# Reordering of the router, position and gate-bias stages in the software-pipelined mixer-output loop on TensorE and VectorE

A Trainium2 kernel in raw Bass, reviewed for correctness before it was run.

## The reference

~~~python
import jax, jax.numpy as jnp
from jax import lax
import numpy as np
D_MODEL = 1024
BATCH = 1
SEQ = 1024
DEPTH = 1
HEAD_DIM = 64
N_Q_HEADS = 8
N_KV_HEADS = 2
Q_PER_KV = N_Q_HEADS // N_KV_HEADS
ATTN_WIDTH = N_Q_HEADS * HEAD_DIM
KV_WIDTH = N_KV_HEADS * HEAD_DIM
WINDOW = 128
ATTN_BLOCK = WINDOW
CONV_WIDTH = D_MODEL // 2
CONV_KERNEL = 31
MIX_WIDTH = ATTN_WIDTH + CONV_WIDTH
IN_WIDTH = ATTN_WIDTH + 2 * KV_WIDTH + 2 * CONV_WIDTH
N_EXPERTS = 32
TOP_K = 4
D_EXPERT = D_MODEL
SWIGLU_LIMIT = 7.0
SWIGLU_ALPHA = 1.702
EXPERT_BLOCK = 128
RMS_EPS = 1e-5
LN_EPS = 1e-5
kernel_name = "hymba_conformer_swa_sink_moe"
def rms_norm(x, g):
    xf = x.astype(jnp.float32)
    y = xf * lax.rsqrt(jnp.mean(xf * xf, axis=-1, keepdims=True) + RMS_EPS)
    return (y * g.astype(jnp.float32)).astype(x.dtype)
def layer_norm(x, g, b):
    xf = x.astype(jnp.float32)
    mu = jnp.mean(xf, axis=-1, keepdims=True)
    xc = xf - mu
    y = xc * lax.rsqrt(jnp.mean(xc * xc, axis=-1, keepdims=True) + LN_EPS)
    return (y * g.astype(jnp.float32) + b.astype(jnp.float32)).astype(x.dtype)
def sliding_window_attention_with_sinks(q, k, v, sinks):
    b, s, _ = q.shape
    L = ATTN_BLOCK
    nb = s // L
    q = q.reshape(b, nb, L, N_KV_HEADS, Q_PER_KV, HEAD_DIM)
    k = k.reshape(b, nb, L, N_KV_HEADS, HEAD_DIM)
    v = v.reshape(b, nb, L, N_KV_HEADS, HEAD_DIM)
    def band(t):
        prev = jnp.concatenate([jnp.zeros_like(t[:, :1]), t[:, :-1]], axis=1)
        return jnp.concatenate([prev, t], axis=2)
    kb, vb = band(k), band(v)
    scores = jnp.einsum('bnqhgd,bnkhd->bnhgqk', q, kb).astype(jnp.float32) * (HEAD_DIM ** -0.5)
    blk = jnp.arange(nb)[:, None, None]
    q_pos = blk * L + jnp.arange(L)[None, :, None]
    k_pos = (blk - 1) * L + jnp.arange(2 * L)[None, None, :]
    valid = (k_pos <= q_pos) & (q_pos - k_pos < WINDOW) & (k_pos >= 0)
    scores = jnp.where(valid[None, :, None, None], scores, -jnp.inf)
    sink = sinks.astype(jnp.float32).reshape(1, 1, N_KV_HEADS, Q_PER_KV, 1, 1)
    sink = jnp.broadcast_to(sink, scores.shape[:-1] + (1,))
    probs = jax.nn.softmax(jnp.concatenate([scores, sink], axis=-1), axis=-1)[..., :-1]
    out = jnp.einsum('bnhgqk,bnkhd->bnqhgd', probs.astype(v.dtype), vb)
    return out.reshape(b, s, ATTN_WIDTH)
def conformer_conv(a, gate, w_dw, b_dw, ln_g, ln_b):
    u = a * jax.nn.sigmoid(gate)
    u = lax.conv_general_dilated(
        u, w_dw[:, None, :].astype(u.dtype), window_strides=(1,),
        padding=[(CONV_KERNEL - 1, 0)],
        dimension_numbers=('NWC', 'WIO', 'NWC'),
        feature_group_count=CONV_WIDTH) + b_dw
    u = layer_norm(u, ln_g, ln_b)
    return jax.nn.silu(u)
def moe_ffn(h, w_router, b_router, w1, b1, w2, b2):
    bsz, s, d = h.shape
    t = bsz * s
    xt = h.reshape(t, d)
    logits = (xt @ w_router + b_router).astype(jnp.float32)
    top_val, top_idx = lax.top_k(logits, TOP_K)
    gates = jax.nn.softmax(top_val, axis=-1)
    n_assign = t * TOP_K
    e_flat = top_idx.reshape(n_assign).astype(jnp.int32)
    tok_flat = jnp.arange(n_assign, dtype=jnp.int32) // TOP_K
    g_flat = gates.reshape(n_assign)
    order = jnp.argsort(e_flat, stable=True)
    e_s, tok_s, g_s = e_flat[order], tok_flat[order], g_flat[order]
    counts = jnp.bincount(e_flat, length=N_EXPERTS).astype(jnp.int32)
    starts = jnp.cumsum(counts) - counts
    padded = (counts + EXPERT_BLOCK - 1) // EXPERT_BLOCK * EXPERT_BLOCK
    pad_end = jnp.cumsum(padded)
    pad_start = pad_end - padded
    dest = pad_start[e_s] + (jnp.arange(n_assign, dtype=jnp.int32) - starts[e_s])
    n_blocks = (n_assign + EXPERT_BLOCK - 1) // EXPERT_BLOCK + N_EXPERTS
    n_rows = n_blocks * EXPERT_BLOCK
    row_tok = jnp.full((n_rows,), t, jnp.int32).at[dest].set(tok_s)
    row_gate = jnp.zeros((n_rows,), jnp.float32).at[dest].set(g_s)
    block_start = jnp.arange(n_blocks, dtype=jnp.int32) * EXPERT_BLOCK
    block_expert = jnp.minimum(jnp.searchsorted(pad_end, block_start, side='right'),
                               N_EXPERTS - 1).astype(jnp.int32)
    x_pad = jnp.concatenate([xt, jnp.zeros((1, d), xt.dtype)], axis=0)
    x_rows = x_pad[row_tok].reshape(n_blocks, EXPERT_BLOCK, d)
    def expert_block(args):
        xb, e = args
        hh = (xb @ w1[e] + b1[e]).reshape(EXPERT_BLOCK, D_EXPERT, 2)
        x_glu = jnp.minimum(hh[..., 0], SWIGLU_LIMIT)
        x_lin = jnp.clip(hh[..., 1], -SWIGLU_LIMIT, SWIGLU_LIMIT)
        act = x_glu * jax.nn.sigmoid(SWIGLU_ALPHA * x_glu) * (x_lin + 1)
        return act @ w2[e] + b2[e]
    y_rows = lax.map(expert_block, (x_rows, block_expert)).reshape(n_rows, d)
    y_rows = y_rows * row_gate[:, None].astype(y_rows.dtype)
    y = jax.ops.segment_sum(y_rows, row_tok, num_segments=t + 1)[:t]
    return y.reshape(bsz, s, d)
def setup_inputs(seed: int = 0) -> dict:
    key = jax.random.key(seed)
    ks = jax.random.split(key, 24)
    f32 = jnp.float32
    def nrm(k, shape, scale):
        return jax.random.normal(k, shape, f32) * scale
    L = DEPTH
    return {
        "x": nrm(ks[0], (BATCH, SEQ, D_MODEL), 1.0),
        "g_mix": 1.0 + nrm(ks[1], (L, D_MODEL), 0.02),
        "w_in": nrm(ks[2], (L, D_MODEL, IN_WIDTH), D_MODEL ** -0.5),
        "b_in": nrm(ks[3], (L, IN_WIDTH), 0.02),
        "sinks": nrm(ks[4], (L, N_Q_HEADS), 0.5),
        "w_dw": nrm(ks[5], (L, CONV_KERNEL, CONV_WIDTH), CONV_KERNEL ** -0.5),
        "b_dw": nrm(ks[6], (L, CONV_WIDTH), 0.02),
        "ln_g": 1.0 + nrm(ks[7], (L, CONV_WIDTH), 0.02),
        "ln_b": nrm(ks[8], (L, CONV_WIDTH), 0.02),
        "g_attn_out": 1.0 + nrm(ks[9], (L, ATTN_WIDTH), 0.02),
        "g_conv_out": 1.0 + nrm(ks[10], (L, CONV_WIDTH), 0.02),
        "w_out": nrm(ks[11], (L, MIX_WIDTH, D_MODEL), MIX_WIDTH ** -0.5),
        "b_out": nrm(ks[12], (L, D_MODEL), 0.02),
        "g_ffn": 1.0 + nrm(ks[13], (L, D_MODEL), 0.02),
        "w_router": nrm(ks[14], (L, D_MODEL, N_EXPERTS), D_MODEL ** -0.5),
        "b_router": nrm(ks[15], (L, N_EXPERTS), 0.01),
        "w1": nrm(ks[16], (L, N_EXPERTS, D_MODEL, 2 * D_EXPERT), D_MODEL ** -0.5),
        "b1": nrm(ks[17], (L, N_EXPERTS, 2 * D_EXPERT), 0.02),
        "w2": nrm(ks[18], (L, N_EXPERTS, D_EXPERT, D_MODEL), D_EXPERT ** -0.5),
        "b2": nrm(ks[19], (L, N_EXPERTS, D_MODEL), 0.02),
        "g_final": 1.0 + nrm(ks[20], (D_MODEL,), 0.02),
    }
def reference(x, g_mix, w_in, b_in, sinks, w_dw, b_dw, ln_g, ln_b, g_attn_out, g_conv_out,
              w_out, b_out, g_ffn, w_router, b_router, w1, b1, w2, b2, g_final):
    split_at = [ATTN_WIDTH, ATTN_WIDTH + KV_WIDTH, ATTN_WIDTH + 2 * KV_WIDTH,
                ATTN_WIDTH + 2 * KV_WIDTH + CONV_WIDTH]
    for l in range(DEPTH):
        u = rms_norm(x, g_mix[l])
        proj = u @ w_in[l] + b_in[l]
        q, k, v, conv_a, conv_gate = jnp.split(proj, split_at, axis=-1)
        attn = sliding_window_attention_with_sinks(q, k, v, sinks[l])
        conv = conformer_conv(conv_a, conv_gate, w_dw[l], b_dw[l], ln_g[l], ln_b[l])
        mixed = jnp.concatenate([rms_norm(attn, g_attn_out[l]),
                                 rms_norm(conv, g_conv_out[l])], axis=-1)
        x = x + (mixed @ w_out[l] + b_out[l])
        x = x + moe_ffn(rms_norm(x, g_ffn[l]), w_router[l], b_router[l],
                        w1[l], b1[l], w2[l], b2[l])
    return rms_norm(x, g_final)
_drawn_inputs = setup_inputs
def setup_inputs(seed=0):
    import zlib
    import numpy as np
    out = dict(_drawn_inputs(seed))
    spreads = {}
    factors = {'sinks': 4.76, 'b_router': 2.713, 'b1': 6.849, 'b2': 7.955, 'g_final': 2.95}
    for name, (base, spread) in spreads.items():
        noise = np.random.default_rng([zlib.crc32(name.encode()), seed]).standard_normal(out[name].shape)
        drawn = base * np.exp(spread * noise) if base else spread * noise
        out[name] = __import__('jax').numpy.asarray(drawn.astype(out[name].dtype))
    for name, factor in factors.items():
        out[name] = (out[name] * factor).astype(out[name].dtype)
    return out
~~~

## The kernel before

This version passed the check below.

Parts that the change does not touch are left out, as marked.

~~~python
import concourse.bass as bass
from concourse import mybir
from contextlib import ExitStack
F32 = mybir.dt.float32
F16 = mybir.dt.float16
BF16 = mybir.dt.bfloat16
U32 = mybir.dt.uint32
I32 = mybir.dt.int32
ALU = mybir.AluOpType
ACT = mybir.ActivationFunctionType
AXX = mybir.AxisListType.X
P = 128
SEQ = 1024
D = 1024
T = SEQ // P
KC = D // P
HEADS, KV, HD = 8, 2, 64
GROUP = HEADS // KV
CW = 512
CT = CW // P
TAPS = 31
NE, TOPK = 32, 4
HALF = 512
UNIT = KC * HALF
KV_UNIT = KC * 256
RING = 3
RAW_SLOT, RAW_BACK = (0, 1, 2, 3, 4, 2), (6, 6, 3, 6, 6, 3)
MIX_UNITS = 6
W1_UNITS, W2_UNITS = 4, 2
ITEM_UNITS = W1_UNITS + W2_UNITS
ITEM_ROWS = 256
WIDTHS = (64, 96, 128, 144, 160, 176, 192, 208, 224, 240, 256)
ITEMS = NE + SEQ * TOPK // ITEM_ROWS
EXTRA = ITEMS - NE
DVE_TOKENS = 704
PARTS = 3
GLU_EVERY = 22
XR = 6
FEW = 16
SPARE = ITEM_ROWS
DVE_SPLIT = 2560
W_SCALE, X_SCALE = 64.0, 16.0
Z_SCALE = W_SCALE * X_SCALE
LIMIT, ALPHA = 7.0, 1.702
EPS = 1e-5
SCORE_SCALE = HD ** -0.5
OUT_SCALE = X_SCALE * D ** 0.5
PARAMS = {}
# ... lines 49 to 53 left out
N_PARAMS = _at
CONSTS = {}
# ... lines 56 to 61 left out
N_CONSTS = _at
def hymba_layer_kernel(nc, x, w_units, w_kv, params, rows, b_v, b_router, w_router, b1, b2, consts, table0, zeros, out):
    h_rows = nc.dram_tensor("h_rows", (SEQ + SPARE, D), F32, kind="Internal").ap()
    y_rows = nc.dram_tensor("y_rows", (SEQ + SPARE, D), F32, kind="Internal").ap()
    table = nc.dram_tensor("slot_table", (NE * SEQ, 2), U32, kind="Internal").ap()
    ctx = ExitStack()
    with ctx:
        def sem(name):
            return ctx.enter_context(nc.semaphore(name))
        raw = ctx.enter_context(nc.sbuf_tensor("raw", [P, RING, UNIT], F32))
        whi = ctx.enter_context(nc.sbuf_tensor("whi", [P, RING, UNIT], F16))
        wlo = ctx.enter_context(nc.sbuf_tensor("wlo", [P, RING, UNIT], F16))
        KB = 256
        arena = ctx.enter_context(nc.sbuf_tensor("arena", [P, 111 * KB + 192], F32))
        ps = ctx.enter_context(nc.psum_tensor("ps", [P, 8, HALF], F32))
# ... lines 77 to 89 left out
        A, B, C, DD, G, E, K = 0, 32 * KB, 56 * KB, 65 * KB, 81 * KB, 93 * KB, 101 * KB
# ... lines 91 to 195 left out
        W_LAST = 3 * ITEMS
# ... lines 197 to 289 left out
        CLIPPED, MADE, SPLIT = (4, 11, 19, 27), (7, 15, 23, 31), (12, 20, 28, 32)
        items_flat = items.rearrange("p a b -> p (a b)")
        N_CONST_DMAS = 16 * 4
# ... lines 293 to 405 left out
        def _(e):
# ... lines 407 to 465 left out
            def probs_t(n):
                b = n // KV
                e.wait_ge(pn_p, 4 * (n + 1))
                if n >= 1:
                    e.wait_ge(pta, n)
                    e.wait_ge(ptd, n)
                for kb in range(0 if b else 1, 2):
                    for j in range(GROUP):
                        last = e.transpose(ps[:, 4 + kb, j * P:(j + 1) * P],
                                           prob[:, n % 2, j, kb * P:(kb + 1) * P], cs["ident"])
                last.then_inc(pt_pe, 1)
            def heads_t(n):
                b, g = n // KV, n % KV
                e.wait_ge(pta, n + 1)
                e.wait_ge(ptd, n + 1)
                if n == 0:
                    e.wait_ge(ve_d, 2)
                else:
                    e.wait_ge(og_a, n)
                first = 0 if b else 1
                for kb in range(first, 2):
                    last = e.matmul(ps[g * HD:(g + 1) * HD, 6, :], v_sb[:, b - 1 + kb, g * HD:(g + 1) * HD],
                                    prob_t[:, kb, :], start=(kb == first), stop=(kb == 1))
                last.then_inc(ot_pe, 1)
            e.wait_ge(tap_d, CT * TAPS)
            e.wait_ge(tap_p, CT * TAPS)
            e.wait_ge(ev_d, 10)
            for h in range(2):
                channel_mean(7 - h, conv[:, :, h * HALF:(h + 1) * HALF], mean_pe)
            scores(0)
            scores(1)
            for h in range(2):
                e.wait_ge(vsq_a, CT * (h + 1))
                channel_mean(7 - h, sq, var_pe)
            def branch_meansq(i):
                e.wait_ge(csq_a, CT * (i + 1))
                e.wait_ge(*((ve_d, 1) if i == 0 else (mse_d, i)))
                channel_mean(7, sq, ms_pe)
            for n in range(2 * T):
                probs_t(n)
                if n + 2 < 2 * T:
                    scores(n + 2)
                heads_t(n)
                if n in (2, 5, 9):
                    branch_meansq((2, 5, 9).index(n))
            def out_half(t, half):
                slot = (4 + half) % RING
                if t == 0:
                    wait_split(e, 4 + half)
                    e.wait_ge(mlo_p, 3 * CT)
                    e.wait_ge(exp_a, 5 * 2 * T)
                if t == T // 2:
                    e.wait_ge(mlo_p, 4 * CT)
                if t >= 2 and half == 0:
                    e.wait_ge(x2_d, t - 1)
                toks = slice(t * P, (t + 1) * P)
                for c in range(2 * CT):
                    at = c * HALF
                    last = product(ps[:, 2 * (t % 2) + half, :], mix_hi[:, c, toks], mix_lo[:, c, toks],
                                   whi[:, slot, at:at + HALF], wlo[:, slot, at:at + HALF], c == 0, c == 2 * CT - 1)
                last.then_inc(out_pe, 1)
            def parts_t(row_pair, bank):
                for part in range(2):
                    to = ps[:, bank + part, :].bitcast(F16)
                    for k in range(KC):
                        last = e.transpose(to[:, k * P:(k + 1) * P], row_pair[:, part * D + k * P:part * D + (k + 1) * P], ident_h)
                return last
            def h_t(t):
                e.wait_ge(hl_d, t + 1)
                if t == 0:
                    e.wait_ge(pta, 2 * T)
                    e.wait_ge(ptd, 2 * T)
                else:
                    e.wait_ge(htl, t)
                    e.wait_ge(hth, t)
                last = parts_t(h_pair[:, t % 2, :], 4)
                last.then_inc(tr_pe, 1)
            def router(t):
                e.wait_ge(htl, t + 1)
                e.wait_ge(hth, t + 1)
                if t == 0:
                    e.wait_ge(og_a, 2 * T)
                    e.wait_ge(b1_t, 1)
                else:
                    e.wait_ge(rc, t)
                for k in range(KC):
                    last = product(ps[:, 6, 0:NE], ht_hi[:, k, :], ht_lo[:, k, :], wr_hi[:, k, :], wr_lo[:, k, :],
                                   k == 0, k == KC - 1)
                last.then_inc(rt_pe, 1)
            def positions(t):
                e.wait_ge(ra, 11 * (t + 1))
                for s in range(t):
                    e.matmul(ps[:, 6, NE:2 * NE], ones_b, mb[:, s, :], start=(s == 0), stop=False)
                e.matmul(ps[:, 6, NE:2 * NE], before_b, mb[:, t, :], start=(t == 0), stop=True)
                e.transpose(ps[0:NE, 6, P:2 * P], gates_g, cs["ident"]).then_inc(gt_pe, 1)
            def gate_bias(t, half):
                e.wait_ge(rc, t + 1)
                if t == 0 and half == 0:
                    e.wait_ge(mse_d, 4)
                elif half or t:
                    e.wait_ge(acc_d, 2 * t + half)
                if t == T - 1 and half == 0:
                    e.wait_ge(items_ready, 1)
                e.matmul(ps[:, 7, :], gt_sb[0:NE, :], b2_sb[0:NE, half * HALF:(half + 1) * HALF],
                         start=True, stop=True).then_inc(gb_pe, 1)
            def count_items():
                e.wait_ge(rc, T)
                e.wait_ge(acc_d, 2 * (T - 1))
                for t in range(T):
                    last = e.matmul(ps[0:NE, 6, 2 * P:2 * P + 1], mb[:, t, :], ones_b[:, 0:1], start=(t == 0), stop=(t == T - 1))
                last.then_inc(cnt_pe, 1)
                e.wait_ge(it_d, 4)
                e.matmul(ps[0:NE, 6, 2 * P + 2:2 * P + 3], cs["before"][0:NE, 0:NE], xe[0:NE, :], start=True, stop=True).then_inc(st_pe, 1)
                e.wait_ge(it_d, 18)
                e.matmul(ps[0:1, 7, 0:4 * ITEMS], cs["ones"][0:NE, 0:1], itm[0:NE, :, :].rearrange("p a b -> p (a b)"),
                         start=True, stop=True).then_inc(row_pe, 1)
            for t in range(T + 3):
                if t == T + 2:
                    count_items()
                if t < T:
                    out_half(t, 0)
                if t == 0:
                    branch_meansq(3)
                if t == 1:
                    e.wait_ge(r_in, 32)
                if 1 <= t <= T:
                    h_t(t - 1)
                if 2 <= t <= T + 1:
                    positions(t - 2)
                if 3 <= t:
                    gate_bias(t - 3, 0)
                if t < T:
                    out_half(t, 1)
                if 3 <= t:
                    gate_bias(t - 3, 1)
                if 1 <= t <= T:
                    router(t - 1)
            def rows_t(block, banks):
                return parts_t(xg_pair[:, block, :], banks)
            def transpose_rows(i, n):
                e.wait_ge(xg_in[0], i * 16 + 32)
                e.wait_ge(xg_in[1], i * 16 + 32)
                e.wait_ge(dch, i * 32 + (DCH0 + CLIPPED[2]))
                with e.If(n > P):
                    rows_t(1, 0)
                rows_t(0, 6).then_inc(t_done, 1)
            def up(u, width):
                slot, pair = u % RING, 2 * (u % 2)
                for tile in range(4):
                    for k in range(KC):
                        at = k * HALF + tile * P
                        last = product(ps[:, pair + tile // 2, (tile % 2) * ITEM_ROWS:(tile % 2) * ITEM_ROWS + width],
                                       whi[:, slot, at:at + P], wlo[:, slot, at:at + P],
                                       xt_hi[:, k, 0:width], xt_lo[:, k, 0:width], k == 0, k == KC - 1)
                last.then_inc(used, 1)
            def all_up(i, width):
                for u in range(W1_UNITS):
                    e.wait_ge(lo_dve, i * ITEM_UNITS + (MIX_UNITS + u + 1))
                    e.wait_ge(lo_pool, i * ITEM_UNITS + (MIX_UNITS + u + 1))
                    if u >= 2:
                        e.wait_ge(dch, i * 32 + (DCH0 + CLIPPED[u - 2]))
                    up(u, width)
            def by_width(n, widths, body):
                if len(widths) == 1:
                    body(widths[0])
                    return
                mid = len(widths) // 2
                with e.If(n <= widths[mid - 1]):
                    by_width(n, widths[:mid], body)
                    e.nop()
                with e.Else():
                    by_width(n, widths[mid:], body)
                    e.nop()
            def down(half, blk, first, last_k):
                slot = (W1_UNITS + half) % RING
                for k in range(first, last_k):
                    at = k * HALF
                    toks = slice(blk * P, (blk + 1) * P)
                    last = product(ps[:, 4 + 2 * half + blk, :], act_hi[:, k, toks], act_lo[:, k, toks],
                                   whi[:, slot, at:at + HALF], wlo[:, slot, at:at + HALF], k == 0, k == KC - 1)
                return last
            def item(i, n_last):
                n = e.value_load(items_flat[0:1, bass.ds(i + 2 * ITEMS, 1)], min_val=0, max_val=ITEM_ROWS)
                e.wait_ge(xt_ready, i + 1)
                by_width(n, WIDTHS, lambda w: all_up(i, w))
                if not n_last:
                    n_next = e.value_load(items_flat[0:1, bass.ds(i + (2 * ITEMS + 1), 1)], min_val=0, max_val=ITEM_ROWS)
                    transpose_rows(i, n_next)
                for half in range(W2_UNITS):
                    e.wait_ge(lo_dve, i * ITEM_UNITS + (MIX_UNITS + W1_UNITS + half + 1))
                    e.wait_ge(lo_pool, i * ITEM_UNITS + (MIX_UNITS + W1_UNITS + half + 1))
                    if half == 0:
                        e.wait_ge(dch, i * 32 + (DCH0 + SPLIT[2]))
                    elif not n_last:
                        e.wait_ge(xt_ready, i + 2)
                    with e.If(n > P):
                        down(half, 1, 0, KC - 2)
                    down(half, 0, 0, KC - 2)
                    if half == 0:
                        e.wait_ge(dch, i * 32 + (DCH0 + SPLIT[3]))
                    with e.If(n > P):
                        down(half, 1, KC - 2, KC)
                    down(half, 0, KC - 2, KC).then_inc(used, 1)
            e.wait_ge(items_ready, 1)
            last_item = e.value_load(items_flat[0:1, W_LAST:W_LAST + 1], min_val=NE - 1, max_val=ITEMS - 1)
            e.wait_ge(xg_in[0], 16)
            e.wait_ge(xg_in[1], 16)
            e.wait_ge(dch, DCH0)
            rows_t(1, 0)
            rows_t(0, 4).then_inc(t_done, 1)
            with e.Fori(0, last_item) as i:
                item(i, False)
            item(last_item, True)
        @block.scalar
        def _(e):
            act_engine[0] = e
            for t in range(T + 1):
                if t < T:
                    e.wait_ge(xin[t % XR], 16 * (t // XR + 1))
                    if t >= 4:
                        e.wait_ge(x_sq, t - 3)
                    e.activation(conv[:, t % 4, :], x_in[:, t % XR, :], ACT.Square,
                                 accum_out=ss1[:, t:t + 1]).then_inc(x_sq, 1)
                if t >= 1:
                    e.wait_ge(x_tr, t)
                    src = ps[:, 2 * ((t - 1) % 2):2 * ((t - 1) % 2) + 2, :].rearrange("p a (k c) -> p (a k) c", c=P)
                    e.activation(u_hi[:, :, (t - 1) * P:t * P], src, ACT.Copy).then_inc(u_hd, 1)
            for u in range(3):
                mixer_split(e, u)
            products = [(c, k) for c in range(CT) for k in range(1, TAPS)]
            def tap_products(ms):
                for m in ms:
                    c, k = products[m]
                    if k == 1:
                        e.wait_ge(ev_d, 2 * c + 2)
                    if m == 0:
                        e.wait_ge(setup, 5)
                    if m >= PARTS:
                        before = products[m - PARTS]
                        e.wait_ge(tap_p, before[0] * TAPS + before[1] + 1)
                    e.activation(tap_part[:, m % PARTS, :], cu[c][:, DVE_TOKENS + k:SEQ + k], ACT.Copy,
                                 scale=par["w_dw"][:, c * TAPS + k:c * TAPS + k + 1]).then_inc(tap_m, 1)
            for n in range(26):
                e.wait_ge(proj, n + 1)
                bank = ps[:, 4 + n % 4, :]
                half = n % 2
                if n < 16 and n % 4 < 2:
                    gi = n // 4 * 2 + half
                    if gi >= 2:
                        e.wait_ge(ev_d, gi - 1)
                    e.activation(sg[:, gi % 2, :], bank, ACT.Sigmoid, scale=1.0 / Z_SCALE,
                                 bias=par["b_gate"][:, n // 4:n // 4 + 1]).then_inc(ev_a, 1)
                elif n >= 16:
                    j = n // 2 - 8
                    if n < 24:
                        e.activation(q_t[:, j, half * HALF:(half + 1) * HALF], bank, ACT.Identity, scale=1.0 / Z_SCALE,
                                     bias=par["b_q"][:, j:j + 1]).then_inc(ev_a, 1)
# ... lines 723 to 869 left out
        def _(e):
# ... lines 871 to 984 left out
                e.wait_ge(den_d, n + 1)
                e.reciprocal(rden[:, n % 2, :], rden[:, n % 2, :]).then_inc(rden_d, 1)
            denominators(0)
            for n in range(2 * T):
                if n + 1 < 2 * T:
                    denominators(n + 1)
                e.wait_ge(pt_pe, n + 1)
                if n >= 1:
                    e.wait_ge(ot_pe, n)
                if n < 2:
                    e.memset(prob_t[:, 0, 0:2], 0.0).then_inc(ptd, 1)
                    e.wait_ge(ptd, n + 1)
                else:
                    e.tensor_copy(prob_t[:, 0, :], ps[:, 4, :]).then_inc(ptd, 1)
                if n + 2 < 2 * T:
                    row_max(n + 2)
                if n in (0, 1):
                    ln_scale(n)
                if n in (1, 4):
                    swish_product(n // 3)
                if n in (2, 5, 9):
                    branch_eps((2, 5, 9).index(n))
                if n in (3, 6, 10):
                    branch_norm((3, 6, 10).index(n))
                if n == 12:
                    mixer_split(e, 6)
            branch_eps(3)
            branch_norm(3)
            def residual(t):
                e.wait_ge(out_pe, 2 * (t + 1))
                e.wait_ge(xb_p, t + 1)
                c = xr[:, t % XR, :]
                e.scalar_tensor_tensor(out=c, in0=ps[:, 2 * (t % 2):2 * (t % 2) + 2, :].rearrange("p a b -> p (a b)"),
                                       scalar=1.0 / Z_SCALE, in1=c, op0=ALU.mult, op1=ALU.add).then_inc(x2_d, 1)
            def normed(t):
                e.wait_ge(rs2_p, t + 1)
                e.scalar_tensor_tensor(out=h_sb, in0=xr[:, t % XR, :], scalar=rs2[:, t:t + 1], in1=g_ffn,
                                       op0=ALU.mult, op1=ALU.mult).then_inc(h_d, 1)
            def h_low(t):
                e.wait_ge(tr_pe, t + 1)
                if t:
                    e.wait_ge(rt_pe, t)
                e.tensor_copy(ht_lo, chunks_of(5)).then_inc(htl, 1)
            def h_parts_low(t):
                e.wait_ge(hh_a, t + 1)
                pair = h_pair[:, t % 2, :]
                e.tensor_tensor(pair[:, D:2 * D], h_sb, pair[:, 0:D], ALU.subtract).then_inc(hl_d, 1)
            def route(t):
                k = 11 * t
                def step(ins, n):
                    ins.then_inc(ra, 1)
                    e.wait_ge(ra, k + n)
                e.wait_ge(rt_pe, t + 1)
                step(e.scalar_tensor_tensor(out=lg, in0=ps[:, 6, 0:NE], scalar=1.0 / Z_SCALE, in1=br_sb, op0=ALU.mult, op1=ALU.add), 1)
                step(e.max(mx8, lg), 2)
                step(e.max_index(ix8, mx8, lg), 3)
                step(e.tensor_copy(ixf, ix8[:, 0:TOPK]), 4)
                step(e.tensor_scalar(nm0, mx8[:, 0:1], -1.0, None, ALU.mult), 5)
                step(e.tensor_tensor(oh[:, t % 2, :, :], cs["iota"].unsqueeze(1).to_broadcast([P, TOPK, NE]),
                                     ixf.unsqueeze(2).to_broadcast([P, TOPK, NE]), ALU.is_equal), 6)
                with nc.allow_low_precision(reason="zeros and ones"):
                    step(e.tensor_reduce(mb[:, t, :], oh[:, t % 2, :, :].rearrange("p k e -> p e k"), AXX, ALU.add), 7)
            def route_gates(t):
                k = 11 * t
                def step(ins, n):
                    ins.then_inc(ra, 1)
                    e.wait_ge(ra, k + n)
                e.wait_ge(ea, t + 1)
                step(e.reciprocal(rse, se), 8)
                gates = pay[:, t, :].rearrange("p (k w) -> p k w", w=2)[:, :, 1].bitcast(F32)
                step(e.tensor_scalar(gates, ex, rse, None, ALU.mult), 9)
                step(e.tensor_tensor(gk, oh[:, t % 2, :, :], gates.unsqueeze(2).to_broadcast([P, TOPK, NE]), ALU.mult), 10)
                if t:
                    e.wait_ge(gt_pe, t)
                step(e.tensor_reduce(gates_g, gk.rearrange("p k e -> p e k"), AXX, ALU.add), 11)
            def place(t):
                def step(ins, n):
                    ins.then_inc(rb, 1)
                    e.wait_ge(rb, 4 * t + n)
                e.wait_ge(gt_pe, t + 1)
                step(e.tensor_tensor(posb, ps[:, 6, NE:2 * NE], cs["base"], ALU.add), 1)
                step(e.tensor_tensor(gk, oh[:, t % 2, :, :], posb.unsqueeze(1).to_broadcast([P, TOPK, NE]), ALU.mult), 2)
                step(e.tensor_reduce(slf, gk, AXX, ALU.add), 3)
                step(e.tensor_copy(slots[:, t, :], slf), 4)
                if t:
                    e.wait_ge(gb_pe, 2 * t)
                e.tensor_copy(gt_sb[0:NE, :], ps[0:NE, 6, P:2 * P]).then_inc(rc, 1)
            def add_bias(t, half):
                e.wait_ge(gb_pe, 2 * t + half + 1)
                c = xr[:, t % XR, half * HALF:(half + 1) * HALF]
                e.tensor_tensor(c, c, ps[:, 7, :], ALU.add).then_inc(acc_d, 1)
            e.wait_ge(b1_t, 1)
            def make_items():
                def step(ins, n):
                    ins.then_inc(it_d, 1)
                    e.wait_ge(it_d, n)
                q = slice(0, NE)
                e.wait_ge(cnt_pe, 1)
                step(e.tensor_copy(cnt[q], ps[q, 6, 2 * P:2 * P + 1]), 1)
                step(e.tensor_scalar(xe[q], cnt[q], float(ITEM_ROWS), None, ALU.is_gt), 2)
                step(e.scalar_tensor_tensor(out=xe[q], in0=cnt[q], scalar=2.0 * ITEM_ROWS, in1=xe[q], op0=ALU.is_gt, op1=ALU.add), 3)
                step(e.scalar_tensor_tensor(out=xe[q], in0=cnt[q], scalar=3.0 * ITEM_ROWS, in1=xe[q], op0=ALU.is_gt, op1=ALU.add), 4)
                e.wait_ge(st_pe, 1)
                step(e.tensor_copy(st[q], ps[q, 6, 2 * P + 2:2 * P + 3]), 5)
                step(e.tensor_tensor(en[q], st[q], xe[q], ALU.add), 6)
                step(e.tensor_scalar(mt[q], cs["extra"][q], st[q], None, ALU.is_ge), 7)
                step(e.scalar_tensor_tensor(out=mt[q], in0=cs["extra"][q], scalar=en[q], in1=mt[q], op0=ALU.is_lt, op1=ALU.mult), 8)
                step(e.tensor_scalar(rr[q], cs["extra"][q], st[q], 1.0, ALU.subtract, ALU.add), 9)
                step(e.tensor_scalar(itm[q, 0, NE:ITEMS], mt[q], cs["e"][q], None, ALU.mult), 10)
                step(e.tensor_copy(itm[q, 0, 0:NE], cs["item_e"][q, 0:NE]), 11)
                step(e.tensor_scalar(t1[q], rr[q], float(ITEM_ROWS), cs["e_row"][q], ALU.mult, ALU.add), 12)
                step(e.tensor_tensor(itm[q, 1, NE:ITEMS], t1[q], mt[q], ALU.mult), 13)
                step(e.tensor_copy(itm[q, 1, 0:NE], cs["item_row"][q, 0:NE]), 14)
                step(e.tensor_scalar(t1[q], rr[q], -float(ITEM_ROWS), cnt[q], ALU.mult, ALU.add), 15)
                step(e.tensor_tensor(itm[q, 2, NE:ITEMS], t1[q], mt[q], ALU.mult), 16)
                step(e.tensor_scalar(itm[q, 2, 0:NE], cs["eye"][q], cnt[q], None, ALU.mult), 17)
                step(e.tensor_scalar(itm[q, 3, :], cs["item_e"][q], 0.0, xe[q], ALU.mult, ALU.add), 18)
                e.wait_ge(row_pe, 1)
                row = ps[0:1, 7, 0:4 * ITEMS]
                step(e.tensor_copy(items_flat[0:1, 0:2 * ITEMS], row[:, 0:2 * ITEMS]), 19)
                step(e.tensor_scalar(items_flat[0:1, 2 * ITEMS:3 * ITEMS], row[:, 2 * ITEMS:3 * ITEMS], float(ITEM_ROWS), None, ALU.min), 20)
                e.tensor_scalar(items_flat[0:1, 3 * ITEMS:4 * ITEMS], row[:, 3 * ITEMS:4 * ITEMS], float(NE - 1), None, ALU.add).then_inc(items_ready, 1)
            for t in range(T + 3):
                if t == T + 2:
                    make_items()
                if 3 <= t:
                    add_bias(t - 3, 0)
                if 1 <= t <= T:
                    h_low(t - 1)
                if 2 <= t <= T + 1:
                    place(t - 2)
                if 3 <= t:
                    add_bias(t - 3, 1)
                if t < T:
                    residual(t)
                if 1 <= t <= T:
                    route(t - 1)
                if t < T:
                    normed(t)
                if 1 <= t <= T:
                    route_gates(t - 1)
                if t < T:
                    h_parts_low(t)
                if t == T:
                    for a in (xt_hi, xt_lo, act_hi):
                        e.memset(a, 0.0).then_inc(dch, 1)
                if t == T + 1:
                    e.wait_ge(tr_pe, T)
                    all_stored(e, h_st)
                    for a in (act_lo, y_sb, glu, lin, act):
                        e.memset(a, 0.0).then_inc(dch, 1)
            mixer_split(e, 7)
            e.wait_ge(dch, DCH0)
            def rows_low(i, n, first=False):
                e.wait_ge(t_done, i + 1)
                if first:
                    e.tensor_copy(xt_hi[:, :, P:2 * P], chunks_of(0))
                    e.tensor_copy(xt_lo[:, :, P:2 * P], chunks_of(1))
                else:
                    after_waits(e)
                    with e.If(n > P):
                        e.tensor_copy(xt_hi[:, :, P:2 * P], chunks_of(0))
                        e.tensor_copy(xt_lo[:, :, P:2 * P], chunks_of(1))
                e.wait_ge(xt_hd, i + 1)
                e.tensor_copy(xt_lo[:, :, 0:P], chunks_of(5 if first else 7)).then_inc(xt_ready, 1)
            def clip(i, u, expert, w):
                e.wait_ge(used, i * ITEM_UNITS + (u + 1))
                e.wait_ge(dch, i * 32 + (DCH0 + (MADE[u - 1] if u else 0)))
                for p in range(2):
                    bank, j = 2 * (u % 2) + p, 2 * u + p
                    e.tensor_scalar(glu[:, p, 0:w], ps[:, bank, 0:w], g_top[:, j, bass.ds(expert, 1)],
                                    g_add[:, j, bass.ds(expert, 1)], ALU.min, ALU.add).then_inc(dch, 1)
                    e.tensor_scalar(lin[:, p, 0:w], ps[:, bank, ITEM_ROWS:ITEM_ROWS + w], l_top[:, j, bass.ds(expert, 1)],
                                    l_low[:, j, bass.ds(expert, 1)], ALU.min, ALU.max).then_inc(dch, 1)
            def make(i, u, expert, w):
                e.wait_ge(sig_a, i * 4 + (u + 1))
                e.scalar_tensor_tensor(out=gs[:, :, 0:w], in0=glu[:, :, 0:w], scalar=X_SCALE / Z_SCALE ** 2, in1=sig[:, :, 0:w],
                                       op0=ALU.mult, op1=ALU.mult).then_inc(dch, 1)
                e.wait_ge(dch, i * 32 + (DCH0 + MADE[u] - 2))
                for p in range(2):
                    e.scalar_tensor_tensor(out=act[:, p, 0:w], in0=lin[:, p, 0:w], scalar=l_add[:, 2 * u + p, bass.ds(expert, 1)],
                                           in1=gs[:, p, 0:w], op0=ALU.add, op1=ALU.mult).then_inc(dch, 1)
            def act_low(i, u, w):
                e.wait_ge(ahi_a, i * 4 + (u + 1))
                e.tensor_tensor(act_lo[:, 2 * u:2 * u + 2, 0:w], act[:, :, 0:w], act_hi[:, 2 * u:2 * u + 2, 0:w],
                                ALU.subtract).then_inc(dch, 1)
            def output(i, half, w):
                e.wait_ge(used, i * ITEM_UNITS + (W1_UNITS + half + 1))
                if half == 0:
                    e.wait_ge(ysc[0], i * 16 + 16)
                    e.wait_ge(ysc[1], i * 16 + 16)
                gate = [idx_all[:, bass.ds(i, 1), blk, 1].bitcast(F32) for blk in range(2)]
                for blk in reversed(range(w // P)):
                    last = e.tensor_scalar(y_sb[:, blk, half * HALF:(half + 1) * HALF], ps[:, 4 + 2 * half + blk, :], gate[blk],
                                           1.0 / Z_SCALE, ALU.mult, ALU.mult)
                last.then_inc(yd, 1)
            def item_of_width(i, expert, w, n_next):
                clip(i, 0, expert, w)
                item_lo_dve(e, i, 2)
                make(i, 0, expert, w)
                for u in (1, 2):
                    clip(i, u, expert, w)
                    act_low(i, u - 1, w)
                    item_lo_dve(e, i, u + 2)
                    make(i, u, expert, w)
                clip(i, 3, expert, w)
                act_low(i, 2, w)
                make(i, 3, expert, w)
                act_low(i, 3, w)
                if n_next is not None:
                    rows_low(i + 1, n_next)
                item_lo_dve(e, i, 5)
                for half in range(W2_UNITS):
                    output(i, half, w)
                    if n_next is not None:
                        item_lo_dve(e, i, 6 + half)
            def item(i, n_last):
                n = e.value_load(items_flat[0:1, bass.ds(i + 2 * ITEMS, 1)], min_val=0, max_val=ITEM_ROWS)
                expert = e.value_load(items_flat[0:1, bass.ds(i, 1)], min_val=0, max_val=NE - 1)
                n_next = None
                if not n_last:
                    n_next = e.value_load(items_flat[0:1, bass.ds(i + (2 * ITEMS + 1), 1)], min_val=0, max_val=ITEM_ROWS)
                with e.If(n > P):
                    item_of_width(i, expert, ITEM_ROWS, n_next)
                with e.Else():
                    item_of_width(i, expert, P, n_next)
            e.wait_ge(items_ready, 1)
            last_item = e.value_load(items_flat[0:1, W_LAST:W_LAST + 1], min_val=NE - 1, max_val=ITEMS - 1)
            rows_low(0, None, first=True)
            e.wait_ge(lists_ready, 1)
            with e.Fori(0, last_item) as i:
                item(i, False)
            item(last_item, True)
            e.wait_ge(gf_in, 16)
            for t in range(T):
                e.wait_ge(f_rs, t + 2)
                e.scalar_tensor_tensor(out=fin[:, t, :], in0=fin[:, t, :], scalar=rs3[:, t:t + 1], in1=g_final,
                                       op0=ALU.mult, op1=ALU.mult).then_inc(f_d, 1)
        @block.gpsimd
        def _(e):
            pool_engine[0] = e
            e.wait_ge(g_in, 16)
            e.tensor_scalar(g_mix, g_mix, OUT_SCALE, 0.0, ALU.mult, ALU.add).then_inc(setup, 1)
            e.wait_ge(id_in, 16)
            def rstd(dst, src, k):
                e.tensor_scalar(dst, src, D * EPS, 0.0, ALU.add, ALU.add).then_inc(eps_p, 1)
                e.wait_ge(eps_p, k)
                return e.tensor_tensor(dst, dst, cs["power"], ALU.pow)
            for t in range(T):
                e.wait_ge(x_sq, t + 1)
                if t == 0:
                    e.wait_ge(setup, 1)
                rstd(rs1[:, t:t + 1], ss1[:, t:t + 1], t + 1).then_inc(x_rs, 1)
            for u in range(3):
                mixer_split(e, u)
            e.wait_ge(c_in, N_CONST_DMAS)
# ... lines 1241 to 1393 left out
def _constants(np):
# ... lines 1395 to 1404 left out
    put("iota", np.tile(np.arange(NE), (P, 1)))
    put("base", np.tile(np.arange(NE) * SEQ, (P, 1)))
# ... lines 1407 to 1413 left out
    put("extra", np.tile(np.arange(EXTRA), (P, 1)))
# ... lines 1415 to 1420 left out
def kernel(**inputs):
# ... lines 1422 to 1461 left out
    args = [nc.dram_tensor(k, v.shape, mybir.dt.from_np(v.dtype), kind="ExternalInput").ap() for k, v in arrays.items()]
    out = nc.dram_tensor("out", (SEQ, D), F32, kind="ExternalOutput").ap()
# ... lines 1464 to 1467 left out
~~~

## The change

The loop over `range(T + 3)` overlaps the output projection of one token tile with normalisation, routing, slot placement and the gate-weighted `b2` bias of earlier tiles. The change issues `positions(t - 2)` and `gate_bias(t - 3, 0)` on TensorE ahead of the transposes in `h_t(t - 1)`. It also puts `place(t - 2)` first in the VectorE trip. Slot positions, and the `rc` count that later stages wait for, should then be ready sooner, with the arithmetic unchanged.

~~~diff
--- before.py
+++ after.py
@@ -587,14 +587,14 @@
                 if t == 0:
                     branch_meansq(3)
                 if t == 1:
                     e.wait_ge(r_in, 32)
-                if 1 <= t <= T:
-                    h_t(t - 1)
                 if 2 <= t <= T + 1:
                     positions(t - 2)
                 if 3 <= t:
                     gate_bias(t - 3, 0)
+                if 1 <= t <= T:
+                    h_t(t - 1)
                 if t < T:
                     out_half(t, 1)
                 if 3 <= t:
                     gate_bias(t - 3, 1)
@@ -1106,14 +1106,14 @@
                 e.tensor_scalar(items_flat[0:1, 3 * ITEMS:4 * ITEMS], row[:, 3 * ITEMS:4 * ITEMS], float(NE - 1), None, ALU.add).then_inc(items_ready, 1)
             for t in range(T + 3):
                 if t == T + 2:
                     make_items()
+                if 2 <= t <= T + 1:
+                    place(t - 2)
                 if 3 <= t:
                     add_bias(t - 3, 0)
                 if 1 <= t <= T:
                     h_low(t - 1)
-                if 2 <= t <= T + 1:
-                    place(t - 2)
                 if 3 <= t:
                     add_bias(t - 3, 1)
                 if t < T:
                     residual(t)
~~~

## The check

The check is the build for the chip, then a run in the instruction-level simulator with its race detector on. The run must end, and the outputs must be finite and agree with the reference within bounds. The ways it can end:

A. it passes
B. a data race: two accesses to the same memory (SBUF, PSUM or DRAM) that nothing orders, a PSUM bank conflict among them
C. a semaphore race: a wait that different increments can meet, or an increment or clear that is not ordered with a wait and can change what the wait sees
D. deadlock or hang: instructions wait on each other for ever, whether the build finds the cycle, the simulator stops, or the run times out
E. NaN or inf turns up in an output or on the way
F. wrong values: finite, but they differ from the reference by more than the check allows
G. a read of memory that was never written or still holds another tile's data, or an access out of bounds
H. the build refuses the kernel: no space, an operand or instruction that the hardware rules do not allow, or a check of the builder such as low-precision accumulation
I. the chip stops the program with an error

## The review, before the run

Only issue order changes, so the risk lies in the cross-engine waits. Each engine runs its own stream in order, and only semaphores tie the streams together (the Trainium skill, "Trainium Architecture — The Big Picture"). A blocked wait therefore holds back everything later on that engine.

**Place of least trust: `place` against `add_bias(…, 0)`, through `gb_pe` and `acc_d`.**
- `place(s)` ends with `if t: e.wait_ge(gb_pe, 2 * t)`, because it overwrites `gt_sb`, which both halves of `gate_bias(s - 1, …)` read. In trip t it is `place(t - 2)`, so it needs `gb_pe >= 2(t - 2)`. That count includes `gate_bias(t - 3, 1)`.
- `gate_bias(t - 3, 1)` executes `e.wait_ge(acc_d, 2 * t + half)`, which is `acc_d >= 2(t - 3) + 1`. It overwrites bank 7, which `add_bias(t - 3, 0)` must have read first.
- In the old VectorE order, `add_bias(t - 3, 0)` came before `place(t - 2)`, so the chain closed. In the new order it comes after.

**Trip t = 3 with numbers.**
- VectorE enters `place(1)`. `gt_pe >= 2` is met by `positions(1)`, and the four `rb` steps finish. It then waits for `gb_pe >= 2`.
- TensorE runs `out_half(3, 0)`, for which `x2_d >= 2` holds from `residual(1)`. It then runs `positions(1)`, for which `ra >= 22` holds from `route_gates(1)` in trip 2.
- `gate_bias(0, 0)` has `rc >= 1` from `place(0)` and `mse_d >= 4`, so `gb_pe` becomes 1.
- `h_t(2)` has `hl_d >= 3` and `htl >= 2` from trip 2. `out_half(3, 1)` adds no wait in this trip.
- `gate_bias(0, 1)` waits for `acc_d >= 1`. The first increment of `acc_d` is `add_bias(0, 0)`, which sits behind the blocked `place(1)`.
- VectorE waits for the second `gb_pe`, and TensorE waits for the first `acc_d`. Neither can advance. The exact counts of the old version leave no room for another incrementer of either semaphore in the omitted lines.

**Trips before that.**
- Trip 1 has no `place` or `gate_bias`, so its order is effectively unchanged.
- In trip 2, `place(0)` skips the `gb_pe` wait because its `t` is 0. It needs `gt_pe >= 1`. `positions(0)` supplies that once `ra >= 11`, set by `route_gates(0)` in trip 1. `h_low(1)` then gets `tr_pe >= 2` from `h_t(1)`, which now follows `positions(0)` and does not depend on `h_low(1)`. Trip 2 completes.

**Checked and found safe.**
- Bank 6: `positions(t - 2)` waits for `ra`, so `route` has read the logits. `router(t - 1)` still waits for `rc >= t - 1`, so `place(t - 2)` has read its columns.
- Banks 4 and 5: `h_t` keeps its `htl` and `hth` waits for both readers.
- Bank 7: the `mse_d` and `acc_d` waits still order reuse. They are the reason for the stall rather than a race.
- `gk`, `posb`, `slf` and `oh`: each `step` waits for its own increment, and `oh` alternates on `t % 2`, so an earlier `place` reads the right copy.
- `gates_g`: `route_gates` still waits for `gt_pe` before overwriting it.
- `gt_sb`: the `gb_pe` wait protects it. Dropping that wait would turn the hang into a race.
- Shapes, dtypes, PSUM accumulation flags and numerics are untouched, and no new instruction is built, so a refusal by the build is unlikely.

The TensorE half of the change is harmless on its own. Moving `place(t - 2)` above `add_bias(t - 3, 0)` closes the cycle. Moving `place` only up to just after `add_bias(t - 3, 0)` would keep the chain open.

Chances: A 2%, B 1%, C 1%, D 94%, E 0.5%, F 0.5%, G 0.5%, H 0.3%, I 0.2%.

Forecast: D

## The result

The version deadlocked.

~~~text
DeadlockException: Deadlock detected!
simulate(): machine quiescent with 14 timeline(s) still parked — deadlock:
  core 0 I-111: parked on SemWait { wait: SyncWait { sync_type: semaphore, id: 199, ant_name: Some("acc_done"), wait_mode: sem_ge_imm, wait_value: Some(2), wait_reg: None }, receive_overhead_ns: 0 }
  core 0 I-13162: parked on SemWait { wait: SyncWait { sync_type: semaphore, id: 170, ant_name: Some("x2_done"), wait_mode: sem_ge_imm, wait_value: Some(4), wait_reg: None }, receive_overhead_ns: 4 }
  core 0 I-14165: parked on SemWait { wait: SyncWait { sync_type: semaphore, id: 198, ant_name: Some("gate_bias_done"), wait_mode: sem_ge_imm, wait_value: Some(2), wait_reg: None }, receive_overhead_ns: 7 }
  core 0 I-14167: parked on DeviceAcquire { device: Engine { engine: DVE, component: WAIT_STAGE }, role: OTHER, parts: DeviceParts { mask: 65535, mode: 0 } }
  core 0 I-14169: parked on DeviceAcquire { device: Engine { engine: DVE, component: WAIT_STAGE }, role: OTHER, parts: DeviceParts { mask: 65535, mode: 0 } }
  core 0 I-16797: parked on SemWait { wait: SyncWait { sync_type: semaphore, id: 171, ant_name: Some("x2_squared"), wait_mode: sem_ge_imm, wait_value: Some(4), wait_reg: None }, receive_overhead_ns: 35 }
  core 0 I-16799: parked on DeviceAcquire { device: Engine { engine: Pool, component: WAIT_STAGE }, role: OTHER, parts: DeviceParts { mask: 65535, mode: 0 } }
  core 0 I-16801: parked on DeviceAcquire { device: Engine { engine: Pool, component: WAIT_STAGE }, role: OTHER, parts: DeviceParts { mask: 65535, mode: 0 } }
  core 0 I-16804: parked on DeviceAcquire { device: Engine { engine: Pool, component: WAIT_STAGE }, role: OTHER, parts: DeviceParts { mask: 65535, mode: 0 } }
  core 0 I-2346: parked on DeviceAcquire { device: Engine { engine: PE, component: WAIT_STAGE }, role: OTHER, parts: DeviceParts { mask: 65535, mode: 0 } }
  core 0 I-2346: parked on SemWait { wait: SyncWait { sync_type: semaphore, id: 199, ant_name: Some("acc_done"), wait_mode: sem_ge_imm, wait_value: Some(1), wait_reg: None }, receive_overhead_ns: 29 }
  core 0 I-2349: parked on DeviceAcquire { device: Engine { engine: PE, component: WAIT_STAGE }, role: OTHER, parts: DeviceParts { mask: 65535, mode: 0 } }
  Core 0: DVE waits for PE, PE waits for DVE.
  The program has branches, so an instruction said to be still to come may never run.
  Core 0: DVE is stuck at I-14165 (TensorCopy, kernel.py:1071): gate_bias_done (Sem198) is 1 and must be >= 2. PE I-2346 (Matmult, kernel.py:569) would add 1, but PE is stuck at it; 14 more instructions would add to it.
[cut]
~~~

## The repair

A later version passed the same check. Against the failing version:

~~~diff
--- before.py
+++ after.py
@@ -1101,24 +1101,24 @@
                 step(e.tensor_scalar(itm[q, 3, :], cs["item_e"][q], 0.0, xe[q], ALU.mult, ALU.add), 18)
                 e.wait_ge(row_pe, 1)
                 row = ps[0:1, 7, 0:4 * ITEMS]
                 step(e.tensor_copy(items_flat[0:1, 0:2 * ITEMS], row[:, 0:2 * ITEMS]), 19)
                 step(e.tensor_scalar(items_flat[0:1, 2 * ITEMS:3 * ITEMS], row[:, 2 * ITEMS:3 * ITEMS], float(ITEM_ROWS), None, ALU.min), 20)
                 e.tensor_scalar(items_flat[0:1, 3 * ITEMS:4 * ITEMS], row[:, 3 * ITEMS:4 * ITEMS], float(NE - 1), None, ALU.add).then_inc(items_ready, 1)
             for t in range(T + 3):
                 if t == T + 2:
                     make_items()
-                if 2 <= t <= T + 1:
-                    place(t - 2)
                 if 3 <= t:
                     add_bias(t - 3, 0)
                 if 1 <= t <= T:
                     h_low(t - 1)
+                if 2 <= t <= T + 1:
+                    place(t - 2)
                 if 3 <= t:
                     add_bias(t - 3, 1)
                 if t < T:
                     residual(t)
                 if 1 <= t <= T:
                     route(t - 1)
                 if t < T:
                     normed(t)
                 if 1 <= t <= T:
~~~

## Which parts matter

Each of these was run through the same check:

- only the part of the repair at lines 1110 to 1111 (from `if 2 <= t <= T + 1:`) of the failing version: deadlocked, as before
- only the part of the repair at lines 1116 to 1116 (from `if 3 <= t:`) of the failing version: failed with a data race ("RaceCondition: Single-core race (core 0) / READ(arena) without proper synchronization with prior op WRITE(arena) which is DVE instruction #335, but this READ is only synchronized with DVE instructions through #332. / Prior Instruction I-14124 : DVE TensorTensor wait:S[gates_transposed]>=1 out=[dt.float32@arena_set+28392:[[28608, 128], [1, 32]]] in=[dt.float32@ps_set+3104:[[4096, 128], [1, 32]], dt.float32@arena_set+26272:[[28608, 128], [1, 32]]] op=AluOpType.add  update:S[slot_step]++1")

## Why

The fault is the position of `place(t - 2)` on VectorE, ahead of `add_bias(t - 3, 0)` in the same trip. `place` ends with `if t:` / `e.wait_ge(gb_pe, 2 * t)` before it copies into `gt_sb`, so `place(1)` needs both halves of `gate_bias(0, …)`. The second half, `gate_bias(0, 1)`, executes `e.wait_ge(acc_d, 2 * t + half)`, which is `acc_d >= 1`. `add_bias(0, 0)` makes that first increment.

Code order in trip t = 3 of the failing version:

- VectorE: `place(1)`, then `add_bias(0, 0)`, then `h_low(2)`, then `add_bias(0, 1)`, then `residual(3)`.
- TensorE: `out_half(3, 0)`, `positions(1)`, `gate_bias(0, 0)`, `h_t(2)`, `out_half(3, 1)`, `gate_bias(0, 1)`, `router(2)`.

`gate_bias(0, 0)` needs `rc >= 1`, which `place(0)` supplied in trip 2, and `mse_d >= 4`. It runs, and `gb_pe` becomes 1. `place(1)` then waits for 2. The holder of the second increment is `gate_bias(0, 1)`, which waits for `acc_d >= 1`. The holder of that increment is `add_bias(0, 0)`, which stands behind `place(1)` on the same engine. The cycle is closed.

The tool's numbers agree. DVE is stuck at a TensorCopy where "gate_bias_done (Sem198) is 1 and must be >= 2", which is `2 * t` for `place(1)`. PE's Matmult I-2346 is parked on "acc_done" with value 1, which is `2 * t + half` for `gate_bias(0, 1)`. The printed `gate_bias` calls make 2 × 8 = 16 increments of `gb_pe`. One is done, I-2346 would make one, and "14 more instructions would add to it". The wait for "x2_done" to reach 4 is a consequence, since `residual(3)` also stands behind `place(1)`.

The repair puts `place(t - 2)` back after `h_low(t - 1)`, and so after `add_bias(t - 3, 0)`. In trip 3, `acc_d` then reaches 1 before VectorE waits for `gb_pe`. `gate_bias(0, 1)` can run, and `place(1)` gets its count of 2. All waits stay, so this cures the cycle and does not merely hide it.

The partial runs do not isolate one half as the cure, because the two halves together form one move:

- Removing only the early call leaves no `place` on VectorE. The only printed increment of `rc` is at the end of `place`, so `router(1)`, which comes in trip 2 and so ahead of every `gate_bias` call on TensorE, would wait for `rc >= 1` without end. The run deadlocked. Its message is not printed, so that exact spot is read from the code.
- Adding only the later call runs `place` twice per trip. In trip 2 the first `place(0)` raises `rb` to 4. The second waits with `e.wait_ge(rb, 4 * t + n)`, that is 1 to 4, all already met, so its steps no longer order one another. The race named is between the `posb` write of step 1 and a later read. The wait on "gates_transposed" for 1 marks `place(0)`. This race comes from the duplicate call and is reported a trip before the cycle could form, so it says nothing about the deadlock.

The TensorE part of the change has nothing to do with the fault. The repaired version keeps `positions` and `gate_bias(t - 3, 0)` ahead of `h_t`, and it passed.

The evidence does not settle whether `place` directly after `add_bias(t - 3, 0)` and before `h_low` would also pass. By the waits it should, but it was not run. No timing is shown either.

## On a chip

On a chip this would hang too: VectorE and TensorE would each wait for an increment that the other makes only after its own blocked wait. This rests on the code's waits and on the Trainium skill, "Debugging Trainium Hangs", which names an unsatisfiable set of semaphore waits as a cause of kernel hangs; no chip run is shown.

## The review in hindsight

The review was right in letter, trip and cycle. The deciding step was to substitute t = 3 into both waits and set them against issue order: "VectorE waits for the second `gb_pe`, and TensorE waits for the first `acc_d`." The tool printed the same two values. Its statement that "The TensorE half of the change is harmless on its own" is confirmed, because the repair leaves that half in place and passes.

One sentence rested on an inference about lines that are not printed. "The exact counts of the old version leave no room for another incrementer of either semaphore in the omitted lines" draws a conclusion about unseen lines from the fact that the old version passed. The tool's count of 14 further instructions later supports it for `gb_pe`. For `acc_d` the printed part of the message gives no such count. The forecast did not suffer.

The remarks that dropping the `gb_pe` wait would cause a race, and that a smaller upward move of `place` would keep the chain open, remain not run.

## What to carry to other kernels

When a stage is moved within one engine's trip of a software pipeline, list every wait inside that stage, including a late one that protects a buffer from being overwritten, and find the instruction that meets it. Then check whether that producer, or anything ahead of it on its own engine, waits for something the moved stage now stands in front of. Do this with real counts at least in the first trip where all stages are active, because guards such as `if t:` can let the earlier trips through. When a repair is a move, testing the deletion or the insertion alone creates a missing or doubled stage, which can have faults of its own, so neither result by itself need explain the original failure.
